# A change to a kernel

A Trainium2 kernel in Tile. Each change is traced through the code before it is run; then its result is given, and at the end why.

## The inputs

From the reference program:

~~~python
D_MODEL = 1024
BATCH = 1
SEQ = 1024
DEPTH = 1
DEC_BATCH = 8
DEC_SEQ = 1
PAST_LEN = 2048
PAGE_SIZE = 128
WINDOWS = (128, 512, 2048)
DILATIONS = (1, 4, 16)
N_GROUPS = 3
H_G = 8
DH_A = 64
A_GROUP = H_G * DH_A
A_QKV = N_GROUPS * A_GROUP
Q_BLOCK = 128
NH_B = 4
DK_B = 256
B_WIDTH = NH_B * DK_B
CONV_B = 4
MLSTM_CHUNK = 64
D_FF = 2816
CONV_F = 3
NUM_BUCKETS = 32
MAX_DISTANCE = 2048
RMS_EPS = 1e-6
IN_SIZES = (A_QKV, A_QKV, A_QKV, B_WIDTH, B_WIDTH, B_WIDTH, B_WIDTH, NH_B, NH_B, D_MODEL, D_MODEL)
IN_COLS = 3 * A_QKV + 4 * B_WIDTH + 2 * NH_B + 2 * D_MODEL
kernel_name = 'dilated_attn_mlstm_gated_hybrid_step'
_drawn_inputs = setup_inputs
def setup_inputs(seed: int = 0) -> dict:
    key = jax.random.key(seed)
    ks = jax.random.split(key, 32)
    f32 = jnp.float32
    def nrm(i, shape, scale):
        return scale * jax.random.normal(ks[i], shape, f32)
    lens = [min(w, PAST_LEN) for w in WINDOWS]
    i_bias = nrm(20, (DEPTH, NH_B), 0.1)
    f_bias = jnp.linspace(3.0, 6.0, NH_B, dtype=f32)[None, :] + nrm(21, (DEPTH, NH_B), 0.1)
    return {
        'x_prompt': nrm(0, (BATCH, SEQ, D_MODEL), 1.0),
        'x_sample': nrm(1, (DEC_BATCH, DEC_SEQ, D_MODEL), 1.0),
        'cache_kv_w128': nrm(2, (DEPTH, DEC_BATCH, lens[0], 2, H_G, DH_A), 1.0),
        'cache_kv_w512': nrm(3, (DEPTH, DEC_BATCH, lens[1], 2, H_G, DH_A), 1.0),
        'cache_kv_w2048': nrm(4, (DEPTH, DEC_BATCH, lens[2], 2, H_G, DH_A), 1.0),
        'state_mlstm_conv': nrm(5, (DEPTH, DEC_BATCH, CONV_B - 1, 2 * B_WIDTH), 1.0),
        'state_mlstm_C': nrm(6, (DEPTH, DEC_BATCH, NH_B, DK_B, DK_B), 0.1),
        'state_mlstm_n': nrm(7, (DEPTH, DEC_BATCH, NH_B, DK_B), 0.1),
        'state_mlstm_m': nrm(8, (DEPTH, DEC_BATCH, NH_B), 1.0),
        'state_ffn_conv': nrm(9, (DEPTH, DEC_BATCH, CONV_F - 1, 2 * D_FF), 1.0),
        'rel_bias': nrm(10, (NUM_BUCKETS, N_GROUPS * H_G), 0.2),
        'norm1_g': 1.0 + nrm(11, (DEPTH, D_MODEL), 0.02),
        'w_in': nrm(12, (DEPTH, D_MODEL, IN_COLS), D_MODEL ** -0.5),
        'mconv_w': nrm(13, (DEPTH, CONV_B, 2 * B_WIDTH), CONV_B ** -0.5),
        'mconv_b': nrm(14, (DEPTH, 2 * B_WIDTH), 0.02),
        'mgate_b': jnp.stack([i_bias, f_bias], axis=1),
        'w_pa': nrm(15, (DEPTH, A_GROUP, D_MODEL), A_GROUP ** -0.5),
        'w_pb': nrm(16, (DEPTH, B_WIDTH, D_MODEL), B_WIDTH ** -0.5),
        'w_o': nrm(17, (DEPTH, D_MODEL, D_MODEL), D_MODEL ** -0.5),
        'norm2_g': 1.0 + nrm(18, (DEPTH, D_MODEL), 0.02),
        'w_up': nrm(19, (DEPTH, D_MODEL, 2 * D_FF), D_MODEL ** -0.5),
        'fconv_w': nrm(22, (DEPTH, CONV_F, 2 * D_FF), CONV_F ** -0.5),
        'fconv_b': nrm(23, (DEPTH, 2 * D_FF), 0.02),
        'w_down': nrm(24, (DEPTH, D_FF, D_MODEL), D_FF ** -0.5),
        'final_norm_g': 1.0 + nrm(25, (D_MODEL,), 0.02),
    }
def setup_inputs(seed=0):
    import zlib
    import numpy as np
    out = dict(_drawn_inputs(seed))
    spreads = {}
    factors = {'rel_bias': 3.809, 'norm2_g': 2.885, 'fconv_b': 3.689, 'final_norm_g': 2.805}
    for name, (base, spread) in spreads.items():
        noise = np.random.default_rng([zlib.crc32(name.encode()), seed]).standard_normal(out[name].shape)
        drawn = base * np.exp(spread * noise) if base else spread * noise
        out[name] = jnp.asarray(drawn.astype(out[name].dtype))
    for name, factor in factors.items():
        out[name] = (out[name] * factor).astype(out[name].dtype)
    return out
~~~

## The kernel

This version passes the check below. Parts that the changes do not touch are left out, as marked.

~~~python
from contextlib import ExitStack
import math
import concourse.bass as bass
import concourse.tile as tile
from concourse import mybir
from concourse._compat import with_exitstack
F32 = mybir.dt.float32
F32R = mybir.dt.float32r
ACTF = mybir.ActivationFunctionType
ALU = mybir.AluOpType
AX = mybir.AxisListType
S = 1024
NB = 8
T = S + NB
DM = 1024
# ... lines 16 to 21 left out
CQB, CKB, CVB, COB, CIF, CGA, CGB = 4608, 5632, 6656, 7680, 8704, 8712, 9736
DFF = 2816
NFF = DFF // 128
# ... lines 25 to 41 left out
):
# ... lines 43 to 48 left out
    dram = ctx.enter_context(tc.tile_pool(name="dram", bufs=1, space=bass.MemoryType.DRAM))
    const = ctx.enter_context(tc.tile_pool(name="const", bufs=1))
# ... lines 51 to 53 left out
    c2 = ap_stack.enter_context(tc.tile_pool(name="c2", bufs=1, reuse_waits="tile"))
    ap_ = ap_stack.enter_context(tc.tile_pool(name="ap", bufs=NA, reuse_waits="tile"))
    class Phase:
# ... lines 57 to 59 left out
        def next(self):
            self.close()
            self.stack = ExitStack()
            self.pool = self.stack.enter_context(tc.tile_pool(name=f"wk{self.n}", bufs=3, reuse_waits="tile"))
            self.n += 1
# ... lines 65 to 68 left out
        def tile(self, *a, **k):
            return self.pool.tile(*a, **k)
    wk = Phase()
    wk.next()
    pp = ctx.enter_context(tc.tile_pool(name="pp", bufs=3, space=bass.MemoryType.PSUM))
    px = ctx.enter_context(tc.tile_pool(name="px", bufs=5, space=bass.MemoryType.PSUM))
    def A(name, cols=T, dt=F32):
        return ap_.tile([128, cols], dt, tag="A", name=name)
# ... lines 77 to 79 left out
    def X(name):
        return px.tile([128, 512], F32, tag="x", name=name)
    def dma_w(out, in_):
        nc.sync.dma_start(out=out, in_=in_)
    def dma_in(out, in_):
        nc.gpsimd.dma_start(out=out, in_=in_)
    def dma_out(out, in_):
        nc.gpsimd.dma_start(out=out, in_=in_)
    in_order = tc.keep_in_program_order
    vec_d = dram.tile([24, 384], F32, name="vec_d")
    rep_d = [dram.tile([n, 128, 384], F32, name=f"rep_d{i}") for i, n in enumerate((2, 6, 8, 8))]
    gate_d = dram.tile([8, S], F32, name="gate_d")
    gates_d = dram.tile([8, NB], F32, name="gates_d")
    mprow_d = dram.tile([32, 2], F32, name="mprow_d")
    mprev_d = dram.tile([4, 8], F32, name="mprev_d")
    mx_d = dram.tile([32, 128], F32, name="mx_d")
    dec_d = dram.tile([32, 1], F32, name="dec_d")
    scs_d = dram.tile([32, 3], F32, name="scs_d")
    ss = const.tile([128, 16], F32, name="ss")
    ident = const.tile([128, 128], F32, name="ident")
    maskT = c2.tile([128, 128], F32, name="maskT")
# ... lines 101 to 103 left out
    def load_x(i):
        xn[i] = A(f"xn{i}")
# ... lines 106 to 111 left out
    gbc = A("gbc")
    dma_w(gbc[:, 0:DM], _bcast(norm1_g, 0, [[0, 128], [1, DM]]))
    dma_w(ident, cst[:, 0:128])
# ... lines 115 to 131 left out
    def split_w(raw, k, m, pin=False):
        if pin and pin == "A":
            hi, lo = A("whi", 1024, F32R), A("wlo", 1024, F32R)
# ... lines 135 to 140 left out
    def split(raw, hi, lo, n, pin=False):
        a = nc.scalar.copy(hi[:, 0:n], raw[:, 0:n])
        b = nc.vector.tensor_tensor(out=lo[:, 0:n], in0=raw[:, 0:n], in1=hi[:, 0:n].bitcast(F32), op=ALU.subtract)
        if pin:
            in_order(a)
            in_order(b)
# ... lines 147 to 159 left out
        ps = X("ppx") if wide and ci else pp.tile([128, 512], F32, tag="pp", name="pp")
# ... lines 161 to 166 left out
    junk = [A("junk0"), A("junk1")]
    hT = acts_kt
    o = in_order
    rst = [wk.tile([128, 4], F32, tag="rst", name="rst", bufs=9) for _ in range(9)]
# ... lines 171 to 186 left out
    def norm1_c(i):
# ... lines 188 to 190 left out
        for k0 in (0, 4):
            ps = X("pxt")
            for k in range(4):
                nc.tensor.transpose(ps[:, k * 128:k * 128 + n], xn[i][0:n, (k0 + k) * 128:(k0 + k + 1) * 128], ident[0:n, 0:n])
            pv = ps.rearrange("p (k t) -> p k t", t=128)[:, :, 0:n]
            hi, lo = act_hi[:, k0:k0 + 4, t0:t0 + n], act_lo[:, k0:k0 + 4, t0:t0 + n]
            o(nc.scalar.copy(hi, pv))
            parts.append((lo, pv, hi))
        return parts
    def norm1_d(parts):
        for lo, pv, hi in parts:
            o(nc.vector.tensor_tensor(out=lo, in0=pv, in1=hi.bitcast(F32), op=ALU.subtract))
# ... lines 203 to 205 left out
    raws.append(raw_w(w_in2[:, AQ:AQ + 128]))
    raws.append(raw_w(w_in2[:, 2 * AQ:2 * AQ + 128]))
# ... lines 208 to 210 left out
    rb = c2.tile([33, 24], F32, name="rb")
    dma_w(rb[0:32, :], rel_bias)
    nc.vector.memset(rb[32:33, :], 1.0)
    ohA = [A("oh"), A("oh")]
# ... lines 215 to 218 left out
    for i in range(9):
# ... lines 220 to 225 left out
        if i in (1, 2, 3):
            first_w.append(split_w(*raws[len(first_w)], pin="A" if i == 3 else True))
    e4 = const.tile([128, 32], F32, name="e4")
    nc.vector.tensor_reduce(out=e4, in_=ident.rearrange("p (c i) -> p i c", c=4), axis=AX.X, op=ALU.add)
# ... lines 230 to 232 left out
    nc.tensor.transpose(pg[:, 0:8], g2row, ident[0:8, 0:8])
    gT = const.tile([128, 8], F32, name="gT")
    nc.vector.tensor_copy(gT, pg[:, 0:8])
    wk.next()
    def wt(shape, name):
        return wk.tile(shape, F32, tag=name, name=name, bufs=1)
    for g in range(3):
        oh = ohA[g // 2][0:33, (g % 2) * 384:(g % 2 + 1) * 384]
        pv = X("pv")
        nc.tensor.matmul(pv[0:8, 0:384], rb[:, g * 8:(g + 1) * 8], oh, start=True, stop=True)
        if g % 2 == 0:
            vecs = A("vec")
        vec = vecs[0:8, (g % 2) * 384:(g % 2 + 1) * 384]
        nc.vector.tensor_copy(vec, pv[0:8, 0:384])
# ... lines 247 to 253 left out
    nc.vector.tensor_copy(rbx, rb.rearrange("k (i h) -> k i h", h=2).unsqueeze(2).to_broadcast([33, 12, 8, 2]))
    pz = wt([128, 3, 256], "pz")
    nc.gpsimd.memset(pz, 0.0)
    qk16 = wt([128, 3, 8, 2], "qk16")
    nc.gpsimd.memset(qk16, 0.0)
    pd = wt([16, 3, 32], "pd")
    nc.gpsimd.memset(pd, 0.0)
    smp = wt([128, 4, 3, 3, 8], "smp")
    stn_d = [dram.tile([S, 12], F32, name=f"stn_d{p}") for p in range(4)]
# ... lines 263 to 268 stand in the diff
    class Unit:
        def __init__(self, pair, g, st):
            self.pair, self.g, self.st = pair, g, st
        def steps(self):
            pair, g = self.pair, self.g
            d = DIL[g]
            self.qkv = [A("qT"), A("kT"), A("vT")]
            evacs = []
            for kind, dst in enumerate(self.qkv):
                def evac(ci, t0, n, ps, kind=kind, dst=dst):
                    npm = min(n, S - t0)
                    if g == 0:
                        dv, sv = dst[:, t0:t0 + npm], ps[:, 0:npm]
                    else:
                        dv = dst[:, 0:S].rearrange("p (r u) -> p r u", r=d)[:, :, t0 // d:(t0 + npm) // d]
                        sv = ps[:, 0:npm].rearrange("p (u r) -> p r u", r=d)
                    if kind == 0:
                        nc.scalar.mul(dv, sv, -0.125)
                    elif kind == 1:
                        nc.scalar.copy(dv, sv)
                    else:
                        nc.vector.tensor_copy(dv, sv)
                    if npm < n:
                        if kind == 0:
                            nc.vector.tensor_scalar(out=smp[:, pair, kind, g, :], in0=ps[:, npm:n], scalar1=-0.125, scalar2=None, op0=ALU.mult)
                        else:
                            nc.vector.tensor_copy(smp[:, pair, kind, g, :], ps[:, npm:n])
                evacs.append(evac)
            if pair == 0 and g == 0:
                for ci in range(len(CHUNKS)):
                    for k in range(3):
                        proj_chunk(first_w[k], hT, evacs[k], ci)
                        yield
            else:
                for kind, evac in enumerate(evacs):
                    col = kind * AQ + g * 512 + pair * 128
                    w = load_w(w_in2[:, col:col + 128])
                    for ci in range(len(CHUNKS)):
                        proj_chunk(w, hT, evac, ci)
                        yield
            attn_tiles(self)
        def slots(self):
            return attn_slots(self)
    def attn_tiles(un):
        pair, g = un.pair, un.g
        qT, kT, vT = un.qkv
        vn = A("vn")
        kn = A("kn")
        keep = ((7,), (1, 3, 5, 7), tuple(range(8)))[g]
        for src, dst, blks in ((vT, vn, tuple(range(8))), (kT, kn, keep)):
            for b0 in range(0, len(blks), 4):
                bl = blks[b0:b0 + 4]
                pt = X("ptr")
                for i, b in enumerate(bl):
                    nc.tensor.transpose(pt[:, i * 128:(i + 1) * 128], src[:, b * 128:(b + 1) * 128], ident)
# ... lines 324 to 331 left out
                else:
                    nc.scalar.copy(dv, sv)
        for kv, src in ((0, kn), (1, vn)):
# ... lines 335 to 337 left out
            elif g == 1:
# ... lines 339 to 344 left out
        for hd in range(2):
            gh = g * 8 + pair * 2 + hd
# ... lines 347 to 354 left out
            bias.append(bt)
        un.vn, un.bias = vn, bias
    def attn_slots(un):
# ... lines 358 to 364 stand in the diff
            prev = (g == 0 and b > 0) or (g == 1 and b % 2 == 1)
            nk = 2 if prev else 1
            return nk, b - (nk - 1)
        G = 4 if g == 2 else 2
        groups = [range(b, b + G) for b in range(0, 8, G)]
        def chained(ms):
            for m in ms:
                in_order(m)
        def stage_s(bs):
            ss_ = [X("s"), X("s")]
            at, c = {}, 0
            for b in bs:
                at[b] = c
                c += span(b)[0] * 128
            def matmuls():
                for b in bs:
                    nk, k0 = span(b)
                    kw = nk * 128
                    for hd in range(2):
                        pr = slice(hd * 64, (hd + 1) * 64)
                        yield nc.tensor.matmul(ss_[hd][:, at[b]:at[b] + kw], qT[pr, b * 128:(b + 1) * 128], kT[pr, k0 * 128:k0 * 128 + kw], start=True, stop=True)
            chained(matmuls())
            for b in bs:
                kw = span(b)[0] * 128
                for hd in range(2):
                    sb = wk.tile([128, 256], F32, tag="sb", name="sb", bufs=8)
                    cm = (g * 8 + b) * 4 + hd
                    cl = (g * 8 + b) * 4 + 2 + hd
                    nc.vector.tensor_tensor_reduce(
                        out=sb[:, 0:kw], in0=ss_[hd][:, at[b]:at[b] + kw], in1=bias[hd][:, 256 - kw:256], scale=1.0, scalar=3e38,
                        op0=ALU.add, op1=ALU.min, accum_out=st[:, cm:cm + 1],
                    )
                    nc.scalar.activation(out=sb[:, 0:kw], in_=sb[:, 0:kw], func=ACTF.Exp, scale=-1.0, bias=st[:, cm:cm + 1], accum_out=st[:, cl:cl + 1])
                    live[(b, hd)] = sb
        def stage_t(bs):
            work = [(b, hd, i) for b in bs for hd in range(2) for i in range(span(b)[0])]
            banks = [work[i:i + 4] for i in range(0, len(work), 4)]
            pts = {}
            def matmuls():
                for bank in reversed(banks):
                    pt = X("pt")
                    for x, (b, hd, i) in reversed(list(enumerate(bank))):
                        yield nc.tensor.transpose(pt[:, x * 128:(x + 1) * 128], live[(b, hd)][:, i * 128:(i + 1) * 128], ident)
# ... lines 408 to 413 left out
            for b in bs:
                for hd in range(2):
                    live.pop((b, hd))
            live[bs] = pts
        def stage_v(bs):
            pts = live.pop(bs)
            def matmuls():
                for b in bs:
# ... lines 422 to 426 left out
                    for i in range(nk):
                        kb = k0 + i
                        for hd in range(2):
                            pr = slice(hd * 64, (hd + 1) * 64)
                            yield nc.tensor.matmul(
                                po[pr, bi * 128:(bi + 1) * 128], vn[:, kb * 128 + hd * 64:kb * 128 + hd * 64 + 64],
                                pts[(b, hd, i)], start=(i == 0), stop=(i == nk - 1),
                            )
            chained(matmuls())
            for b in bs:
# ... lines 437 to 440 left out
                if g == 0:
                    nc.any.tensor_copy(oT[:, half * 512:(half + 1) * 512], po)
                else:
                    hr = d // 2
                    dv = oT[:, 0:S].rearrange("p (u r) -> p r u", r=d)[:, half * hr:(half + 1) * hr, :]
                    nc.any.tensor_copy(dv, po.rearrange("p (r u) -> p r u", r=hr))
        n = len(groups)
        for x in range(n + 2):
            if x < n:
                stage_s(groups[x])
            if 0 <= x - 2 < n:
# ... lines 452 to 457 stand in the diff
            sv = st[:, g * 32:(g + 1) * 32].rearrange("p (b k) -> p b k", k=4)
            if g == 0:
                dma_out(_bcast(stn_d[pair][:, :], 0, [[12, 128], [1536, 8], [1, 4]]), sv)
            elif g == 1:
# ... lines 462 to 464 left out
                for q in range(2):
                    dma_out(_bcast(stn_d[pair][:, :], q * 12 + 8, [[192, 64], [24, 8], [1, 4]]), sv[q * 64:(q + 1) * 64])
    def combine_b(pair):
# ... lines 468 to 473 stand in the diff
        in_order(tt(out=M, in0=nm[0], in1=nm[1], op=ALU.min))
        tt(out=M, in0=M, in1=nm[2], op=ALU.min)
        e = [fw[:, 2 + g] for g in range(3)]
# ... lines 477 to 482 stand in the diff
        tt(out=den, in0=el[0], in1=el[1], op=ALU.add)
        tt(out=den, in0=den, in1=el[2], op=ALU.add)
        nc.vector.reciprocal(den, den)
# ... lines 486 to 533 stand in the diff
        sb = wk.tile([16, 387], F32, tag="ssb", name="ssb", bufs=1)
        nc.scalar.copy(sb, pb[0:16, 0:387])
# ... lines 536 to 565 stand in the diff
        for g in range(3):
            vt = vts[g]
# ... lines 568 to 577 stand in the diff
        for hd in range(2):
# ... lines 579 to 584 stand in the diff
    def gates_proj():
        dma_w(maskT, cst[:, 128:256])
        gsb = A("gsb")
        gb_sb = c2.tile([8, 1], F32, name="gb_sb")
# ... lines 589 to 594 left out
    def gates_log():
        ig = G("ig")
        fx = G("fx")
        for dst, r0 in ((ig, 0), (fx, 4)):
            dma_in(dst[:, 0:128], gate_d[r0:r0 + 4, :].rearrange("h (c t) -> (h c) t", t=128))
            dma_in(dst[:, 128:129], gates_d[r0:r0 + 4, :].rearrange("h (b u) -> (h b) u", u=1))
        lf = G("lf")
# ... lines 602 to 609 stand in the diff
        nc.vector.tensor_tensor(out=gb, in0=ga, in1=ga, op=ALU.mult)
        nc.vector.tensor_scalar(out=gc, in0=gb, scalar1=1.0 / 17.0, scalar2=1.0 / 15.0, op0=ALU.mult, op1=ALU.add)
# ... lines 612 to 617 stand in the diff
        def scan(src, op, name):
            cur = src
            for i, d in enumerate((1, 2, 4, 8, 16, 32, 64)):
                nxt = G(f"{name}{i}")
# ... lines 622 to 650 stand in the diff
        nc.vector.tensor_copy(rows[:, 0:128], aa[:, 0:128])
        nc.scalar.activation(out=rows[:, 128:256], in_=mxx[:, 0:128], func=ACTF.Exp, scale=-1.0, bias=mprev)
        nmxl = c2.tile([32, 1], F32, name="nmxl")
        nc.vector.tensor_scalar(out=nmxl, in0=mxx[:, 127:128], scalar1=-1.0, scalar2=None, op0=ALU.mult)
        nc.scalar.activation(out=rows[:, 256:384], in_=aa[:, 0:128], func=ACTF.Exp, bias=nmxl)
        emt = G("emt")
        nc.vector.tensor_tensor(out=emt[:, 0:128], in0=bcum[:, 0:128], in1=mxx[:, 0:128], op=ALU.add)
        nc.scalar.activation(out=rows[:, 384:512], in_=emt[:, 0:128], func=ACTF.Exp, scale=-1.0)
        decr = c2.tile([32, 1], F32, name="decr")
        nc.scalar.activation(out=decr, in_=mprev, func=ACTF.Exp, bias=nmxl)
        dma_out(dec_d[:, :], decr)
# ... lines 662 to 670 stand in the diff
        nc.vector.tensor_scalar(out=scs[:, 5:6], in0=scs[:, 4:5], scalar1=-1.0, scalar2=None, op0=ALU.mult)
        nc.scalar.activation(out=scs[:, 0:1], in_=scs[:, 3:4], func=ACTF.Exp, bias=scs[:, 5:6])
        nc.scalar.activation(out=scs[:, 1:2], in_=ig[:, 128:129], func=ACTF.Exp, bias=scs[:, 5:6])
        nc.scalar.activation(out=scs[:, 2:3], in_=scs[:, 5:6], func=ACTF.Exp)
        for h in range(4):
# ... lines 676 to 681 stand in the diff
        dma_in(decb, _bcast(dec_d[:, :], 0, [[0, 128], [1, 32]]))
        sc8 = c2.tile([8, 4, 3], F32, name="sc8")
        dma_in(sc8, scs_d[:, :].rearrange("(h b) k -> b h k", b=8))
        scb = c2.tile([128, 96], F32, name="scb")
        dma_in(scb, _bcast(scs_d[:, :], 0, [[0, 128], [1, 96]]))
        scb3 = scb.rearrange("p (h b k) -> p h b k", b=8, k=3)
        pcx = X("pcx")
        for i in range(4):
            nc.tensor.transpose(pcx[:, i * 32:(i + 1) * 32], rows[:, i * 128:(i + 1) * 128], ident[0:32, 0:32])
        gcol = c2.tile([128, 128], F32, name="gcol")
        nc.vector.tensor_copy(gcol, pcx[:, 0:128])
        return gcol, decb, sc8, scb3
    tga_d = dram.tile([DM, T], F32, name="tga_d")
    tgb_d = dram.tile([512, T], F32, name="tgb_d")
# ... lines 696 to 699 left out
    def gate_steps(dst_d, col0, js):
        for j in js:
            tg = A("tga")
            def evac(ci, t0, n, ps, tg=tg):
                nc.scalar.activation(out=tg[:, t0:t0 + n], in_=ps[:, 0:n], func=ACTF.Tanh, scale=0.5)
            w = load_w(w_in2[:, col0 + j * 128:col0 + (j + 1) * 128])
            for ci in range(len(CHUNKS)):
                proj_chunk(w, hT, evac, ci)
                yield
            dma_out(dst_d[j * 128:(j + 1) * 128, :], tg[:, 0:T])
    def gate_a(j):
        tg = A("tga")
        gate(tg, CGA + j * 128)
        dma_out(tga_d[j * 128:(j + 1) * 128, :], tg[:, 0:T])
    def gate_b(j):
        tg = A("tgb0")
        gate(tg, CGB + j * 128)
        dma_out(tgb_d[j * 128:(j + 1) * 128, :], tg[:, 0:T])
    def rows_load(srcs, alloc):
        tiles, c = [], 128
        for src in srcs:
            n, at = src.shape[0], 0
            while at < n:
                if c == 128:
                    tiles.append([alloc(), 0])
                    c = 0
                step = min(n - at, 128 - c)
                dma_w(tiles[-1][0][c:c + step, :], src[at:at + step, :])
                c += step
                at += step
                tiles[-1][1] = c
        return tiles
    def rows_T(tiles, out):
        p0 = 0
        for t, cnt in tiles:
            ps = X("prow")
            in_order(nc.tensor.transpose(ps[:, 0:cnt], t[0:cnt, :], ident[0:cnt, 0:cnt]))
            nc.scalar.copy(out[:, p0:p0 + cnt], ps[:, 0:cnt])
            p0 += cnt
# ... lines 739 to 801 stand in the diff
    for stage in range(12):
# ... lines 803 to 826 stand in the diff
                dma_out(kvs[g][0].rearrange("b o k h c -> b (o k) (h c)")[:, kv, pair * 128:(pair + 1) * 128], sn_d[pair][(kv + 1) * 24 + g * 8:(kv + 1) * 24 + g * 8 + 8, :])
    wk.next()
    ut = c2.tile([128, 11, 16], F32, name="ut")
    qm = c2.tile([128, 2, 256], F32, name="qm")
# ... lines 831 to 833 left out
    def conv_in(j, col, scl):
        u = A("u", UW)
# ... lines 836 to 838 left out
        def evac(ci, t0, n, ps):
            npm = min(n, S - t0)
            nc.scalar.copy(u[:, 3 + t0:3 + t0 + npm], ps[:, 0:npm])
            if npm < n:
                nc.scalar.copy(sv[:, :, 3], ps[:, npm:n])
# ... lines 844 to 846 left out
        z = A("z", ZW)
# ... lines 848 to 850 left out
        th = A("th", ZW)
# ... lines 852 to 854 left out
    class Head:
        def __init__(self, h):
            self.h = h
            self.q, self.k, self.o = [None, None], [None, None], [None, None]
            self.vt = [None, None]
            self.va = {}
            self.C = [None, None]
            self.kw, self.P, self.num = {}, {}, {}
            self.new = wk.tile([128, 4, 2, 8], F32, tag="new", name="new", bufs=2)
            self.steps = [
                lambda: self.qk(1, 0), lambda: self.qk(1, 1), lambda: self.qk(0, 0), lambda: self.qk(0, 1),
                lambda: self.v(0), lambda: self.v(1), lambda: self.ogate(0), lambda: self.ogate(1),
            ]
# ... lines 868 to 873 left out
        def ogate(self, f):
            o = A("tO")
# ... lines 876 to 881 left out
        def v(self, f):
            vt = A("vTm")
            def evac(ci, t0, n, ps):
                nc.scalar.copy(vt[:, t0:t0 + n], ps[:, 0:n])
# ... lines 886 to 889 left out
        def weights(self):
            WT = A("WT")
            dma_in(WT[:, 0:S], _bcast(mx_d[:, :], self.h * 1024, [[0, 128], [1, 1024]]))
            w3 = WT[:, 0:S].rearrange("p (c t) -> p c t", t=128)
            nc.vector.tensor_tensor(out=w3, in0=w3, in1=maskT.unsqueeze(1).to_broadcast([128, 8, 128]), op=ALU.add)
# ... lines 895 to 898 left out
        def stage_a(self, c):
            i = self.h * 8 + c
            cs = slice(c * 128, (c + 1) * 128)
            pk = X("pkm")
            for f in range(2):
                nc.tensor.transpose(pk[:, f * 128:(f + 1) * 128], self.k[f][:, cs], ident)
            for f in range(2):
                nc.tensor.transpose(pk[:, 256 + f * 128:256 + (f + 1) * 128], self.vt[f][:, cs], ident)
# ... lines 907 to 913 left out
            for f in range(2):
                nc.tensor.matmul(s[:, 0:128], self.k[f][:, cs], self.q[f][:, cs], start=(f == 0), stop=(f == 1))
# ... lines 916 to 918 left out
        def stage_b(self, c):
            i = self.h * 8 + c
            cs = slice(c * 128, (c + 1) * 128)
            va, kw, P = self.va.pop(c), self.kw.pop(c), self.P.pop(c)
            num = wk.tile([128, 257], F32, tag="num", name="num", bufs=2)
            if c:
                ni = X("ni")
                for f in range(2):
                    nc.tensor.matmul(ni[:, 0:257], self.q[f][:, cs], self.C[f], start=(f == 0), stop=(f == 1))
# ... lines 928 to 949 left out
        def stage_c(self, c):
            cs = slice(c * 128, (c + 1) * 128)
            hn = self.num.pop(c)
            ph = X("ph")
            bt = wk.tile([128, 2, 128], F32, tag="bt", name="bt", bufs=2)
            for f in range(2):
                nc.tensor.transpose(ph[:, f * 128:(f + 1) * 128], hn[:, f * 128:(f + 1) * 128], ident)
            for f in range(2):
                nc.vector.scalar_tensor_tensor(out=bt[:, f, :], in0=self.o[f][:, cs], scalar=1.0, in1=ph[:, f * 128:(f + 1) * 128], op0=ALU.add, op1=ALU.mult)
            dma_out(bT_d[self.h * 256:(self.h + 1) * 256, cs].rearrange("(f p) t -> p f t", p=128), bt)
# ... lines 960 to 980 left out
        def new_tokens(self, stage):
# ... lines 982 to 985 left out
            if stage == 0:
                self.nat = []
                for w in range(3):
                    ps = X("pnat")
                    t = t8(f"nat{w}")
                    for f in range(2):
                        nc.tensor.transpose(ps[0:8, f * 128:(f + 1) * 128], new[:, w, f, :], ident)
                    nc.vector.tensor_copy(t, ps[0:8, 0:256])
                    self.nat.append(t)
# ... lines 995 to 998 left out
                self.vms = dram.tile([8, 256], F32, name=f"vms{h}")
# ... lines 1000 to 1003 left out
            if stage == 1:
# ... lines 1005 to 1020 left out
            if stage == 1:
                self.c0 += [self.load_state(b) for b in range(4, NB)]
            if stage in (1, 2):
                self.vb = A("vb", 1024)
                dma_in(self.vb, _bcast(self.vms[:, :], (stage - 1) * 1024, [[0, 128], [1, 1024]]))
                for b in range(4 * (stage - 1), 4 * stage):
                    c0 = self.c0[b]
                    for f in range(2):
                        c = 2 * (b % 2) + f
                        m = nc.tensor.matmul(self.pn[32 * c:32 * c + 32, 0:256], qm[:, f, b * 32:(b + 1) * 32], c0[:, f * 256:(f + 1) * 256], start=(b < 2), stop=(b >= NB - 2))
                        if b % 2 or f:
                            in_order(m)
# ... lines 1033 to 1036 left out
            if stage == 3:
                c8, v8 = self.c8, self.nat[2]
                nc.vector.tensor_scalar(out=v8, in0=v8, scalar1=c8[:, 2:3], scalar2=None, op0=ALU.mult)
                ns = wk.tile([128, 256], F32, tag="kw", name="ns", bufs=2)
                nc.scalar.copy(ns, self.pn[:, 0:256])
# ... lines 1042 to 1060 left out
        after = Head(h + 1) if h < 3 else None
# ... lines 1062 to 1066 left out
        ps = X("put")
# ... lines 1068 to 1086 left out
    xp = ctx.enter_context(tc.tile_pool(name="xp", bufs=8, reuse_waits="tile"))
    wk.next()
    def M16(name, dt=F32):
        return wk.tile([128, T], dt, tag="M16", name=name, bufs=16)
    def R(name):
        return wk.tile([128, T], F32, tag="R", name=name, bufs=2)
# ... lines 1093 to 1104 left out
    for j in range(KT):
        mg.append(xp.tile([128, T], F32, tag="x1", name="mg"))
# ... lines 1107 to 1115 left out
        def evac_a(ci, t0, n, ps, tg=mg[j]):
# ... lines 1117 to 1120 left out
        def evac_b(ci, t0, n, ps, tg=tgb[j], m=mg[j]):
# ... lines 1122 to 1135 left out
    ps = X("pxs")
# ... lines 1137 to 1155 left out
        def evac_o(ci, t0, n, ps, j=j, xt=xt, xj=xj, finish=finish):
# ... lines 1157 to 1190 left out
        ps = X("prb")
# ... lines 1192 to 1198 left out
        return wk.tile([128, cols], dt, tag="A3", name=name, bufs=NF)
# ... lines 1200 to 1276 left out
        ps = pp.tile([128, 512], F32, tag="pp", name="ppd") if banks[0] % 2 else X("ppd")
# ... lines 1278 to 1299 left out
    steps = [(j, half) for j in range(NFF) for half in range(2)]
# ... lines 1301 to 1351 left out
def kernel(**inputs):
# ... lines 1353 to 1359 left out
    for name in _INS:
        a = _np.ascontiguousarray(inputs[name])
        arrays[f"in_{name}_dram"] = a
        args.append(nc.dram_tensor(f"in_{name}_dram", a.shape, _mybir.dt.from_np(a.dtype), kind="ExternalInput").ap())
    for name, a in zip(("cst", "oneh"), _constants()):
        arrays[f"in_{name}_dram"] = a
        args.append(nc.dram_tensor(f"in_{name}_dram", a.shape, F32, kind="ExternalInput").ap())
    for i, shape in enumerate(_OUTS):
        args.append(nc.dram_tensor(f"out_{i}_dram", shape, F32, kind="ExternalOutput").ap())
# ... lines 1369 to 1372 left out
~~~

## The check

Each version is built for the chip and then run in the instruction-level simulator with its race detector on. The run must end, and the outputs must be finite and agree with the reference within bounds. A version can fail by a data race, a semaphore race, a deadlock, NaN or inf, wrong values, a read of memory that it has not written, or a refusal by the build. The simulator fills memory that was never written with NaN and refuses most reads of bytes that still belong to an earlier tile. Tile gives a tile its slot at its first write; tiles of one tag take their slots in the order in which the code first writes them, while other ready work may be reordered; a deadlock over slots is found when the kernel is built. The race detector takes semaphore waits and drains, with what follows from them, as order. Queue order serves between TensorE's matmuls and transposes, except in the row-tile case below; on another engine it does not order a compute instruction's write after an earlier compute instruction's read, whatever the distance. It also counts as data races, when nothing orders them, two engines on one PSUM bank and 32-partition quadrant, reads included; two matmuls from different row tiles of one tiling mode into one bank and quadrant; and two Pool instructions in which different Q7 cores both read or both write the same 16 partitions, the cores being counted from each operand's start partition. A wait on an engine's compute instruction covers its earlier compute instructions. Most reads of SBUF or PSUM bytes last written under another tensor's name are refused, padding included.

## Change 1, to the kernel above

~~~diff
--- before.py
+++ after.py
@@ -263,6 +263,7 @@
     f_d = [dram.tile([48, 128], F32, name=f"f_d{p}") for p in range(4)]
     sn_d = [dram.tile([72, 128], F32, name=f"sn_d{p}") for p in range(4)]
     aT_d = dram.tile([512, T], F32, name="aT_d")
+    o_d = [[dram.tile([128, S], F32, name=f"o_d{p}_{g}") for g in range(3)] for p in range(4)]
     bT_d = dram.tile([DM, T], F32, name="bT_d")
     def perm(ap, g):
         return ap.rearrange("p (r u) -> p u r", r=DIL[g]) if g else ap
@@ -358,7 +359,7 @@
         pair, g, st = un.pair, un.g, un.st
         d = DIL[g]
         (qT, kT, _), vn, bias = un.qkv, un.vn, un.bias
-        oT = un.oT = A("oT")
+        oT = A("oT")
         live = {}
         pos = [None, None]
         def span(b):
@@ -452,6 +453,8 @@
                 stage_v(groups[x - 2])
             if 0 <= x - 1 < n:
                 stage_t(groups[x - 1])
+            if x == n + 1:
+                dma_out(o_d[pair][g][:, :], oT[:, 0:S])
             yield
     def combine_a(pair, st):
         for g in range(3):
@@ -468,6 +471,7 @@
         tt = nc.vector.tensor_tensor
         sg = wk.tile([128, 8, 3, 2, 2], F32, tag="sg", name="sg", bufs=2)
         dma_in(sg.rearrange("p b g k h -> p b (g k h)"), _bcast(stn_d[pair][:, :], 0, [[12, 128], [1536, 8], [1, 12]]))
+        yield
         fw = wk.tile([128, 8, 8, 2], F32, tag="fw", name="fw", bufs=2)
         M, den = fw[:, 0], fw[:, 1]
         nm = [sg[:, :, g, 0, :] for g in range(3)]
@@ -477,6 +481,7 @@
         for g in range(3):
             tt(out=e[g], in0=M, in1=nm[g], op=ALU.subtract)
         nc.scalar.activation(out=fw[:, 2:5], in_=fw[:, 2:5], func=ACTF.Exp)
+        yield
         el = [fw[:, 5 + g] for g in range(3)]
         for g in range(3):
             tt(out=el[g], in0=e[g], in1=sg[:, :, g, 1, :], op=ALU.mult)
@@ -486,48 +491,76 @@
         ff = wk.tile([128, 3, 2, 8], F32, tag="ff", name="ff", bufs=2)
         for g in range(3):
             tt(out=ff[:, g].rearrange("p h b -> p b h"), in0=e[g], in1=den, op=ALU.mult)
+        yield
         ps = X("pst")
         nc.tensor.transpose(ps[0:48, 0:128], ff.rearrange("p g h b -> p (g h b)"), ident)
         fr = wk.tile([48, 128], F32, tag="fr", name="fr", bufs=2)
-        nc.vector.tensor_copy(fr, ps[0:48, 0:128])
+        nc.scalar.copy(fr, ps[0:48, 0:128])
         dma_out(f_d[pair][:, :], fr)
-    def combine_c(pair, oT):
+        yield
+    def combine_c(pair):
         tt = nc.vector.tensor_tensor
-        for g in range(3):
-            t = A("fbc")
+        acc = None
+        loaded = {}
+        def load(g):
+            t, v = A("fbc"), A("ob")
             dma_in(t[:, 0:S], _bcast(f_d[pair][:, :], g * 2048, [[1024, 2], [0, 64], [1, 1024]]))
-            in_order(tt(out=oT[g][:, 0:S], in0=oT[g][:, 0:S], in1=t[:, 0:S], op=ALU.mult))
-        tt(out=oT[0][:, 0:S], in0=oT[0][:, 0:S], in1=oT[1][:, 0:S], op=ALU.add)
-        tt(out=oT[0][:, 0:S], in0=oT[0][:, 0:S], in1=oT[2][:, 0:S], op=ALU.add)
-        dma_out(aT_d[pair * 128:(pair + 1) * 128, 0:S], oT[0][:, 0:S])
+            dma_in(v[:, 0:S], o_d[pair][g][:, :])
+            loaded[g] = t, v
+        load(0)
+        yield
+        load(1)
+        yield
+        for g in range(3):
+            t, v = loaded.pop(g)
+            in_order(tt(out=v[:, 0:S], in0=v[:, 0:S], in1=t[:, 0:S], op=ALU.mult))
+            if g == 0:
+                acc = v
+                load(2)
+            else:
+                tt(out=acc[:, 0:S], in0=acc[:, 0:S], in1=v[:, 0:S], op=ALU.add)
+            if g == 2:
+                dma_out(aT_d[pair * 128:(pair + 1) * 128, 0:S], acc[:, 0:S])
+            yield
     def sample_a(pair):
         ps = X("psn")
         nc.tensor.transpose(ps[0:72, 0:128], smp[:, pair].rearrange("p k g b -> p (k g b)"), ident)
         sn = wk.tile([72, 128], F32, tag="sn", name="sn", bufs=2)
         nc.vector.tensor_copy(sn, ps[0:72, 0:128])
         dma_out(sn_d[pair][:, :], sn)
-    def sample_b(pair):
+    def sample_steps(pair):
         tt = nc.vector.tensor_tensor
         sc = wk.tile([128, 3, 16], F32, tag="sc", name="sc", bufs=2)
-        for g in range(3):
+        kq = {}
+        def load(g):
             kt = A("kt", 1024)
             W = min(WIN[g], 2048)
             dma_w(kt.rearrange("p (b c) -> p b c", b=8), _bcast(caches[g], pair * 128, [[DIL[g] * 1024, 128], [W * 1024, 8], [1, 128]]))
             qb = A("qb", 1024)
             dma_in(qb, _bcast(sn_d[pair][:, :], g * 1024, [[0, 128], [1, 1024]]))
+            kq[g] = kt, qb
+        load(0)
+        yield
+        load(1)
+        yield
+        for hd in range(2):
+            pr = slice(hd * 64, (hd + 1) * 64)
+            tt(out=qk16[pr, :, :, hd], in0=smp[pr, pair, 0], in1=smp[pr, pair, 1], op=ALU.mult)
+        vd = wk.tile([128, 3, 8, 2], F32, tag="vd", name="vd", bufs=1)
+        nc.vector.tensor_copy(vd, smp[:, pair, 2].unsqueeze(3).to_broadcast([128, 3, 8, 2]))
+        yield
+        for g in range(3):
+            kt, qb = kq.pop(g)
             in_order(tt(out=qb, in0=qb, in1=kt, op=ALU.mult))
             nc.vector.tensor_reduce(out=sc[:, g, :], in_=qb.rearrange("p (i c) -> p i c", c=64), axis=AX.X, op=ALU.add)
-        return sc
-    def sample_c(pair, sc):
-        tt = nc.vector.tensor_tensor
+            if g == 0:
+                load(2)
+            yield
         vts = []
         for g in range(3):
             vts.append(A("vt", 1024))
             W = min(WIN[g], 2048)
             dma_w(vts[g].rearrange("p (b c) -> p b c", b=8), _bcast(caches[g], 512 + pair * 128, [[DIL[g] * 1024, 128], [W * 1024, 8], [1, 128]]))
-        for hd in range(2):
-            pr = slice(hd * 64, (hd + 1) * 64)
-            tt(out=qk16[pr, :, :, hd], in0=smp[pr, pair, 0], in1=smp[pr, pair, 1], op=ALU.mult)
         pb = X("psb")
         for g in range(3):
             nc.tensor.matmul(pb[0:16, g * 129:(g + 1) * 129], rbx[:, g * 4 + pair].rearrange("k b h -> k (b h)"), ohs[:, g, :], start=True, stop=True)
@@ -536,30 +569,31 @@
         psc = X("psc")
         for g in range(3):
             nc.tensor.transpose(psc[0:16, g * 129:g * 129 + 128], sc[:, g, :], ident)
+        for g in range(3):
             nc.tensor.matmul(psc[0:16, g * 129 + 128:g * 129 + 129], qk16[:, g].rearrange("p b h -> p (b h)"), ones[:, 0:1], start=True, stop=True)
+        yield
         s4 = wk.tile([16, 4], F32, tag="s4", name="s4", bufs=2)
         nc.vector.tensor_tensor_reduce(out=sb, in0=psc[0:16, 0:387], in1=sb, scale=1.0, scalar=3e38, op0=ALU.add, op1=ALU.min, accum_out=s4[:, 0:1])
         nc.scalar.activation(out=sb, in_=sb, func=ACTF.Exp, scale=-1.0, bias=s4[:, 0:1], accum_out=s4[:, 1:2])
+        yield
         nc.vector.reciprocal(s4[:, 2:3], s4[:, 1:2])
         nc.vector.tensor_scalar(out=sb, in0=sb, scalar1=s4[:, 2:3], scalar2=None, op0=ALU.mult)
-        return sb, vts
-    def sample_d(pair, sb, vts):
         sb3 = sb.rearrange("p (g j) -> p g j", g=3)
+        for g in range(3):
+            nc.vector.tensor_scalar(out=pd[:, g, 0:16], in0=ident[0:16, 0:16], scalar1=sb3[:, g, 128:129], scalar2=None, op0=ALU.mult)
+        yield
         ppt = X("ppt")
         for g in range(3):
             nc.tensor.transpose(ppt[:, g * 16:(g + 1) * 16], sb3[:, g, 0:128], ident[0:16, 0:16])
+        pv = X("pv16")
+        for g in range(3):
+            nc.tensor.transpose(pv[0:16, g * 128:(g + 1) * 128], vd[:, g].rearrange("p b h -> p (b h)"), ident)
         for g in range(3):
             pzv = _bcast(pz[:, g, :], 0, [list(pz.ap[0]), [34, 8], [1, 2]])
             nc.vector.tensor_copy(pzv, ppt[:, g * 16:(g + 1) * 16].rearrange("p (b h) -> p b h", h=2))
-        vd = wk.tile([128, 3, 8, 2], F32, tag="vd", name="vd", bufs=1)
-        nc.vector.tensor_copy(vd, smp[:, pair, 2].unsqueeze(3).to_broadcast([128, 3, 8, 2]))
-        pv = X("pv16")
-        for g in range(3):
-            nc.tensor.transpose(pv[0:16, g * 128:(g + 1) * 128], vd[:, g].rearrange("p b h -> p (b h)"), ident)
         v16 = wk.tile([16, 384], F32, tag="v16", name="v16", bufs=1)
         nc.scalar.copy(v16, pv[0:16, 0:384])
-        for g in range(3):
-            nc.vector.tensor_scalar(out=pd[:, g, 0:16], in0=ident[0:16, 0:16], scalar1=sb3[:, g, 128:129], scalar2=None, op0=ALU.mult)
+        yield
         po = X("pos")
         for g in range(3):
             nc.tensor.matmul(po[0:32, 0:128], pd[:, g, :], v16[:, g * 128:(g + 1) * 128], start=(g == 0), stop=False)
@@ -568,10 +602,10 @@
             for b in range(NB):
                 c = b % 4
                 m = nc.tensor.matmul(po[32 * c:32 * c + 32, 0:128], pz[:, g, b * 32:(b + 1) * 32], vt[:, b * 128:(b + 1) * 128], start=(g == 0 and b == c and c > 0), stop=(g == 2 and b >= 4))
-                if b:
-                    in_order(m)
+                in_order(m)
         so = wk.tile([128, 128], F32, tag="dg", name="so", bufs=2)
         nc.vector.tensor_copy(so, po[:, 0:128])
+        yield
         pt = X("pso")
         nc.tensor.matmul(pt[:, 0:16], so, e4[:, 0:16], start=True, stop=True)
         asT = wk.tile([128, 8], F32, tag="asT", name="asT", bufs=1)
@@ -579,6 +613,7 @@
             pr = slice(hd * 64, (hd + 1) * 64)
             nc.vector.tensor_copy(asT[pr, :], pt[pr, 0:16].rearrange("p (b h) -> p h b", h=2)[:, hd, :])
         dma_out(aT_d[pair * 128:(pair + 1) * 128, S:T], asT)
+        yield
     gt = {}
     def G(name, n=129):
         return wk.tile([32, n], F32, tag="gate", name=name, bufs=8)
@@ -602,8 +637,10 @@
         ga = G("ga")
         gb = G("gbt")
         gc = G("gct")
+        yield
         in_order(nc.vector.scalar_tensor_tensor(out=ga, in0=fx, scalar=-1.0, in1=fx, op0=ALU.mult, op1=ALU.min))
         nc.scalar.activation(out=ga, in_=ga, func=ACTF.Exp)
+        yield
         nc.vector.tensor_scalar(out=gb, in0=ga, scalar1=2.0, scalar2=None, op0=ALU.add)
         nc.vector.reciprocal(gb, gb)
         nc.vector.tensor_tensor(out=ga, in0=ga, in1=gb, op=ALU.mult)
@@ -612,6 +649,8 @@
         for d in (13, 11, 9, 7, 5, 3, 1):
             nc.vector.tensor_tensor(out=gc, in0=gc, in1=gb, op=ALU.mult)
             nc.vector.tensor_scalar(out=gc, in0=gc, scalar1=1.0 / d, scalar2=None, op0=ALU.add)
+            if d % 3 == 1:
+                yield
         nc.vector.tensor_tensor(out=gc, in0=gc, in1=ga, op=ALU.mult)
         nc.vector.tensor_scalar(out=lf, in0=fx, scalar1=0.0, scalar2=None, op0=ALU.min)
         nc.vector.scalar_tensor_tensor(out=lf, in0=gc, scalar=-2.0, in1=lf, op0=ALU.mult, op1=ALU.add)
@@ -622,29 +661,38 @@
                 nc.vector.tensor_copy(nxt[:, 0:d], cur[:, 0:d])
                 nc.vector.tensor_tensor(out=nxt[:, d:128], in0=cur[:, d:128], in1=cur[:, 0:128 - d], op=op)
                 cur = nxt
+                if d in (2, 16, 64):
+                    yield
             return cur
-        bcum = scan(lf, ALU.add, "cs")
+        bcum = yield from scan(lf, ALU.add, "cs")
         aa = G("aa")
         nc.vector.tensor_tensor(out=aa[:, 0:128], in0=ig[:, 0:128], in1=bcum[:, 0:128], op=ALU.subtract)
-        amax = scan(aa, ALU.max, "cm")
+        amax = yield from scan(aa, ALU.max, "cm")
         gt.update(ig=ig, lf=lf, bcum=bcum, aa=aa, amax=amax)
         lastc = c2.tile([32, 2], F32, name="lastc")
         nc.vector.tensor_copy(lastc[:, 0:1], bcum[:, 127:128])
         nc.vector.tensor_copy(lastc[:, 1:2], amax[:, 127:128])
         dma_out(mprow_d[:, :], lastc)
+        yield
     def gates_max():
         l4 = c2.tile([4, 16], F32, name="l4")
         dma_in(l4, mprow_d[:, :].rearrange("(h c) k -> h (c k)", c=8))
         mp4 = c2.tile([4, 9], F32, name="mp4")
         nc.vector.memset(mp4[:, 0:1], 0.0)
+        yield
         for c in range(8):
             in_order(nc.vector.scalar_tensor_tensor(out=mp4[:, c + 1:c + 2], in0=l4[:, 2 * c + 1:2 * c + 2], scalar=mp4[:, c:c + 1], in1=l4[:, 2 * c:2 * c + 1], op0=ALU.max, op1=ALU.add))
         dma_out(mprev_d[:, :], mp4[:, 0:8])
         dma_out(mmp.rearrange("o b h -> h (o b)"), mp4[:, 8:9])
+        yield
     def gates_rows():
         ig, lf, bcum, aa, amax = (gt[k] for k in ("ig", "lf", "bcum", "aa", "amax"))
         mprev = c2.tile([32, 1], F32, name="mprev")
         dma_in(mprev, mprev_d[:, :].rearrange("h (c u) -> (h c) u", u=1))
+        m0 = c2.tile([32, 1], F32, name="m0")
+        for h in range(4):
+            dma_in(m0[h * 8:(h + 1) * 8, :], st_m[0][:, h:h + 1])
+        yield
         mxx = G("mxx")
         in_order(nc.vector.tensor_scalar(out=mxx[:, 0:128], in0=amax[:, 0:128], scalar1=mprev, scalar2=None, op0=ALU.max))
         rows = A("rows")[0:32, 0:512]
@@ -662,9 +710,7 @@
         negmx = G("negmx")
         nc.vector.tensor_scalar(out=negmx[:, 0:128], in0=mxx[:, 0:128], scalar1=-1.0, scalar2=None, op0=ALU.mult)
         dma_out(mx_d[:, :], negmx[:, 0:128])
-        m0 = c2.tile([32, 1], F32, name="m0")
-        for h in range(4):
-            dma_in(m0[h * 8:(h + 1) * 8, :], st_m[0][:, h:h + 1])
+        yield
         scs = c2.tile([32, 8], F32, name="scs")
         nc.vector.tensor_tensor(out=scs[:, 3:4], in0=lf[:, 128:129], in1=m0, op=ALU.add)
         nc.vector.tensor_tensor(out=scs[:, 4:5], in0=scs[:, 3:4], in1=ig[:, 128:129], op=ALU.max)
@@ -676,6 +722,7 @@
             dma_out(mms[0][:, h:h + 1], scs[h * 8:(h + 1) * 8, 4:5])
         dma_out(scs_d[:, :], scs[:, 0:3])
         gt["rows"] = rows
+        yield
     def gates_cols():
         rows = gt["rows"]
         decb = c2.tile([128, 32], F32, name="decb")
@@ -739,63 +786,72 @@
         return out
     def row_tile():
         return wk.tile([128, 128], F32, tag="rowsT", name="rowsT", bufs=4)
-    def weave(slots, steps, n):
-        slots = list_of(slots)
+    def weave(unit, steps, n, plan):
+        slots, ns, at = (unit.slots(), 4 if unit.g == 2 else 6, 0) if unit else (iter(()), 0, 0)
         for i in range(n):
-            while slots.todo and slots.at * n <= i * slots.n:
-                slots.run()
+            if at * n <= i * ns and at < ns:
+                next(slots, None)
+                at += 1
+            for gen in plan.get(i, ()):
+                next(gen, None)
             next(steps, None)
-        while slots.todo:
-            slots.run()
-        for _ in steps:
-            pass
-    class list_of:
-        def __init__(self, unit):
-            self.n = 4 if unit.g == 2 else 6
-            self.at = 0
-            self.gen = unit.slots()
-        @property
-        def todo(self):
-            return self.at < self.n
-        def run(self):
-            next(self.gen, None)
-            self.at += 1
-    def extras(stage):
+        for gen in (slots, steps):
+            for _ in gen:
+                pass
+    def tables_steps():
+        mcv_r = rows_load([mconv_w[0].rearrange("i (j p) -> (i j) p", p=128), mconv_b.rearrange("o (j p) -> (o j) p", p=128)], row_tile)
+        mst_r = rows_load([st_conv[0].rearrange("b i (j p) -> (b i j) p", p=128)], row_tile)
+        yield
+        mcv = got["mcv"] = rows_T(mcv_r, c2.tile([128, 80], F32, name="mcv"))
+        m3 = mcv.rearrange("p (i j) -> p i j", j=16)
+        nc.vector.tensor_scalar(out=m3[:, :, 0:8], in0=m3[:, :, 0:8], scalar1=0.5, scalar2=None, op0=ALU.mult)
+        nc.vector.tensor_scalar(out=m3[:, :, 8:16], in0=m3[:, :, 8:16], scalar1=1.0 / 32.0, scalar2=None, op0=ALU.mult)
+        yield
+        got["mst"] = rows_T(mst_r, c2.tile([128, 384], F32, name="mst"))
+        yield
+    def plan_of(stage):
         pair, g = divmod(stage, 3)
+        plan = {}
+        def at(gen, *steps):
+            for i in steps:
+                plan.setdefault(i, []).append(gen)
         if pair:
             if g == 0:
-                combine_b(pair - 1)
-                got["sc"] = sample_b(pair - 1)
+                got["cb"], got["sa"], got["cc"] = combine_b(pair - 1), sample_steps(pair - 1), combine_c(pair - 1)
+                at(got["cb"], 0, 4, 5, 7)
+                at(got["sa"], 1, 2, 3, 6, 8)
             elif g == 1:
-                combine_c(pair - 1, got["oT"][pair - 1])
-                got["sb"] = sample_c(pair - 1, got["sc"])
+                at(got["sa"], 0, 2, 3, 5, 6, 8)
+                at(got["cc"], 3, 5, 8)
             else:
-                sample_d(pair - 1, *got["sb"])
+                at(got["sa"], 1)
+                at(got["cc"], 3, 6)
         if stage == 1:
-            gates_log()
+            got["gl"] = gates_log()
+            at(got["gl"], *range(9))
         elif stage == 2:
-            gates_max()
+            at(got["gl"], *range(9))
+            got["gm"] = gates_max()
+            at(got["gm"], 8)
         elif stage == 3:
-            gates_rows()
-        elif stage == 5:
-            got["gates"] = gates_cols()
+            at(got["gm"], 1)
+            got["gr"] = gates_rows()
+            at(got["gr"], 3)
+        elif stage == 4:
+            at(got["gr"], 4, 7)
         elif stage == 7:
-            got["mcv_r"] = rows_load([mconv_w[0].rearrange("i (j p) -> (i j) p", p=128), mconv_b.rearrange("o (j p) -> (o j) p", p=128)], row_tile)
-            got["mst_r"] = rows_load([st_conv[0].rearrange("b i (j p) -> (b i j) p", p=128)], row_tile)
+            got["tb"] = tables_steps()
+            at(got["tb"], 0)
         elif stage == 8:
-            mcv = got["mcv"] = rows_T(got["mcv_r"], c2.tile([128, 80], F32, name="mcv"))
-            m3 = mcv.rearrange("p (i j) -> p i j", j=16)
-            nc.vector.tensor_scalar(out=m3[:, :, 0:8], in0=m3[:, :, 0:8], scalar1=0.5, scalar2=None, op0=ALU.mult)
-            nc.vector.tensor_scalar(out=m3[:, :, 8:16], in0=m3[:, :, 8:16], scalar1=1.0 / 32.0, scalar2=None, op0=ALU.mult)
-            got["mst"] = rows_T(got["mst_r"], c2.tile([128, 384], F32, name="mst"))
-    got = {"oT": {}}
-    sts = [wk.tile([128, 96], F32, tag="st", name="st", bufs=2) for _ in range(2)]
-    units = []
-    for stage in range(12):
+            at(got["tb"], 2, 7)
+        return plan
+    got = {}
+    units = [None] * 12
+    def unit(stage):
         pair, g = divmod(stage, 3)
-        if g == 0:
-            st = sts[pair] if pair < 2 else wk.tile([128, 96], F32, tag="st", name="st", bufs=2)
-        units.append(Unit(pair, g, st))
+        st = units[stage - 1].st if g else wk.tile([128, 96], F32, tag="st", name="st", bufs=2)
+        units[stage] = Unit(pair, g, st)
+    unit(0)
     for _ in units[0].steps():
         pass
     gates_proj()
@@ -803,24 +859,25 @@
         pair, g = divmod(stage, 3)
         un = units[stage]
         if stage < 11:
-            weave(un, units[stage + 1].steps(), 9)
+            unit(stage + 1)
+            weave(un, units[stage + 1].steps(), 9, plan_of(stage))
         else:
-            weave(un, gate_steps(tga_d, CGA, range(2)), 6)
+            weave(un, gate_steps(tga_d, CGA, range(2)), 6, plan_of(stage))
         if g == 2:
-            got["oT"][pair] = [units[pair * 3 + i].oT for i in range(3)]
             combine_a(pair, un.st)
             sample_a(pair)
-        extras(stage)
+        if stage == 5:
+            got["gates"] = gates_cols()
     gcol, decb, sc8, scb3 = got["gates"]
     mcv3 = got["mcv"].rearrange("p (i j) -> p i j", j=16)
     mst4 = got["mst"].rearrange("p (b i j) -> p j b i", b=8, i=3)
-    combine_b(3)
-    sc = sample_b(3)
-    gate_a(2)
-    sb = sample_c(3, sc)
-    gate_a(3)
-    sample_d(3, *sb)
-    combine_c(3, got["oT"][3])
+    cb, sa, cc = combine_b(3), sample_steps(3), combine_c(3)
+    weave(None, gate_steps(tga_d, CGA, (2, 3)), 6, {
+        0: (sa, cb, sa, sa), 1: (cb, sa), 2: (cb, sa), 3: (cb, sa, sa), 4: (sa, cc), 5: (sa, sa, cc),
+    })
+    for gen in (sa, cc):
+        for _ in gen:
+            pass
     for g in range(3):
         for kv in range(2):
             for pair in range(4):
~~~

### Trace

1. Hunks in order.
- `o_d` adds twelve DRAM tiles [128, 1024].
- `attn_slots` keeps `oT` local and, at `x == n + 1`, DMAs `oT[:, 0:S]` to `o_d[pair][g]`.
- `combine_b` becomes a generator; `fr` is now copied by ScalarE.
- `combine_c` becomes a generator; it reloads tiles "fbc" and "ob" (tag A) and accumulates into `acc`.
- `sample_b/c/d` merge into `sample_steps`. `qk16`, `vd` and `pd` are written earlier, the `psc` matmuls follow all the transposes, and every `po` matmul is pinned in order.
- The gates functions get yields, and the `m0` loads move up.
- `weave` takes a `plan` keyed by step. `tables_steps` and `plan_of` replace `extras`, and units are created one stage ahead.
- The tail runs pair 3's generators through `weave(None, ...)` and drains `sa` and `cc`.

2. Does `attn_slots` reach `x == n + 1`? For g = 0 or 1, G = 2, so n = 4 and x runs 0 to 5, which matches `ns` = 6. For g = 2, G = 4, so n = 2 and x runs 0 to 3, which matches 4. At x = n+1 the call `stage_v(groups[n-1])` precedes the `dma_out`, so both halves of `oT` have been written by then. With n = 9 and ns = 6, slot 5 fires at i = 8 (45 <= 48). Any remainder is drained by `for gen in (slots, steps)`. `o_d` is fully written at every stage.

3. `combine_b` yields four times: after the `sg` load, after the Exp, after `ff`, and after the `f_d` store. The plan `at(got["cb"], 0, 4, 5, 7)` makes four calls in a nine-step stage. `combine_a` for that pair ran after the preceding g = 2 stage, so `stn_d` is written in program order before `sg` is loaded. The ScalarE read of PSUM into `fr` is legal. The count agrees.

4. `sample_steps` yields: load 0, load 1, `qk16`/`vd`, three products, scores, Exp, `pd`, `ppt`/`pv`, `po`, `asT`. That is 2+1+3+1+1+1+1+1+1 = 12. The plan gives 5 at g = 0 (1, 2, 3, 6, 8), 6 at g = 1 (0, 2, 3, 5, 6, 8) and 1 at g = 2 (1), so 12. In stage 11 index 1 is below 6 and therefore runs. Sampling for pairs 0 to 2 completes.

5. Does moving the `psc` matmuls alter values? Each transpose writes columns g*129 to g*129+127, and each matmul writes column g*129+128 with `start=True`. The Trainium skill on PSUM says that `first_mm` clears bits, not data, over the bank. Nothing accumulates here, so every column keeps its value.

6. The `po` group: `pd` with g = 0 has `start=True` on quadrant 0, and the `pz` matmuls with c > 0 start their own quadrants at b == c. The b = 0 matmul has `start=False` and follows in quadrant 0. Pinning b = 0 as well only fixes program order further. The start flags are unchanged.

7. `combine_c` yields five times: load(0), load(1), then g = 0, 1 and 2. The output store is guarded: `if g == 2: dma_out(aT_d[pair * 128:(pair + 1) * 128, 0:S], acc[:, 0:S])`, so it happens only in the fifth `next`. The plan gives `at(got["cc"], 3, 5, 8)` at g = 1 and `at(got["cc"], 3, 6)` at g = 2.
- First trip, pair 0: stage 4 (n = 9) runs three calls and stage 5 (n = 9) runs indices 3 and 6. Five calls; rows 0 to 127 are stored.
- Middle trip, pair 1: stages 7 and 8, both n = 9. Five calls; rows 128 to 255 are stored.
- Last trip, pair 2: stage 10 (n = 9) gives three calls.

8. Stage 11 takes the other branch: `weave(un, gate_steps(tga_d, CGA, range(2)), 6, plan_of(stage))`. Inside, `for i in range(n)` runs i = 0 to 5 and reads `plan.get(i, ())`. Key 3 runs, which is the g = 1 product and add. Key 6 is never looked up, so the fifth `next` for pair 2 is not made.

9. Is the generator drained elsewhere? `weave` ends by draining only `(slots, steps)`. The tail rebinds `cb, sa, cc = combine_b(3), sample_steps(3), combine_c(3)`, and its `for gen in (sa, cc)` drains these new objects. `got["cc"]` still holds pair 2's generator, and no printed line advances it after stage 11. So `aT_d[256:384, 0:S]` is never stored. The only other printed writer, `aT_d[pair * 128:(pair + 1) * 128, S:T]`, covers just the eight sample columns.

10. Who reads those bytes? `aT_d` holds the attention result that feeds the later projection with the w_pa weights; its load lies in left-out lines. The removed `combine_c` stored every pair's 128 rows there, and the prompt output needs all 512. Rows 256 to 383 of the 1024 prompt columns are 512 KiB of a DRAM tile that nothing wrote, so the load meets never-written memory.

11. Pair 3 for comparison: the tail plan gives `cc` at 4 and 5, then drains the remaining three steps, so rows 384 to 511 are stored. `cb` gets calls at 0, 1, 2 and 3, and `f_d` is stored before `cc` starts at 4. Only pair 2 is lost.

12. Gates: `gl` may be called 18 times over stages 1 and 2. Its yields are 2, then 2 inside the polynomial (d = 13, 7 and 1 all give d % 3 == 1, so 3, which corrects the 2), then 3 per scan, then 1: 2+3+6+1 = 12. It is done by stage 2 index 2. `gm` has two yields, at stage 2 index 8 and stage 3 index 1. `gr` has three, at stage 3 index 3 and stage 4 indices 4 and 7, and `gates_cols` follows stage 5. All complete. `tb` has three yields and three calls.

13. Slots of tag A: the value of `NA` is left out, so no total can be formed. Keeping `oT` for one stage instead of until `combine_c` lowers one part of the demand and the double loads raise another; that stays open.

14. Ranking: the missing fifth step of pair 2 is certain on every schedule, while slot pressure is only possible. The forecast is that the run reads the unwritten prompt columns of `aT_d` rows 256 to 383. The NaN with which the simulator fills them would follow from that read, so the read of never-written memory is expected as the first failure.

Verdict before the run: it reads memory that it has not written, or goes out of bounds (chance of passing: 4 in 100).

### Result

The version produced NaN or inf.

~~~text
NonfiniteError: aT_d_409 has 131072 nan elements, 99.2248062015504%
~~~

## Trying a fix

Step 8 found this fault. The message's 131072 NaN elements are 128 rows by 1024 prompt columns, and 99.2248062015504% is that share of 128 × 1032: pair 2's rows of `aT_d`, whose store waits at key 6 while stage 11 ends at index 5.

~~~diff
--- before.py
+++ after.py
@@ -826,5 +826,5 @@
             else:
                 at(got["sa"], 1)
-                at(got["cc"], 3, 6)
+                at(got["cc"], 3, 5)
         if stage == 1:
             got["gl"] = gates_log()
~~~

Key 5 exists both in the nine-step stages and in stage 11, so pairs 0 to 2 each get five calls and every store of `aT_d` is made. The patched step allocates no tile and reads ones loaded a stage earlier, so slot trouble is unlikely. Pair 2's newly made multiply, add and store change the schedule, and a race or wrong value that the NaN hid could still show. Chance of passing: 88 in 100.

The patched version passed the check.

The run confirms that with key 5 pair 2's store is made and that no race or wrong value lay behind the NaN; the patched version was not run on a chip. The patch cures the fault and keeps the change, giving up only one step of spacing before the last product in stages 5 and 8. Draining pair 2's generator after stage 11 would be another place to mend; that was not run.

## Why change 1 failed

The rule comes from the code: `weave` looks up plan keys only in `for i in range(n)`, and a generator's store runs only if enough `next` calls reach it. Before the change, `extras` ran the whole `combine_c` in one call after stage 10, so no loop length could cut it short. A chip would be harmed too (not run): it would use leftover DRAM bytes as pair 2's attention output.

The trace in hindsight. Step 8 decided it: n = 6 in stage 11 leaves key 6 unread; step 9 closed off any later drain. The counts in step 7 hold on recount.

Step 1 is false in "every `po` matmul is pinned in order": only the matmuls of the `b` loop get `in_order(m)`; the printed `pd` matmuls do not.

Step 9 says that the tail "rebinds" `cc`; the printed stage loop keeps pair 2's generator in `got["cc"]`, and the tail's `cc` is a separate name. Its conclusion that no printed line advances that generator holds.

Step 14 expected "the read of never-written memory" as the failure; the run reports NaN in `aT_d` instead, so the verdict's class was wrong, though the missing store it rested on was right.

Step 10 rested on left-out lines for the reader of `aT_d`; the message agrees with such a read. Step 13 left the slots of tag A open; the patched version allocates the same tiles and passed, so they suffice.

To carry over. When straight calls become generators driven by a step plan, count each generator's `next` calls against its yields for every stage, using that stage's own loop length, and check that every generator with steps left is drained, also when a later one gets a similar name.
